# A change to a kernel

A Trainium2 kernel in raw Bass. Each change is traced through the code before it is run; then its result is given, and at the end why.

## The inputs

From the reference program:

~~~python
D_MODEL = 2048
BATCH = 1
SEQ = 256
DEPTH = 1
HEAD_DIM = 128
D_MIX = D_MODEL
POOL_WIDTH = D_MIX // 4
N_POOL_GROUPS = 4
POOL_GROUP_DIM = POOL_WIDTH // N_POOL_GROUPS
POOL_WINDOWS = (2, 4, 8, 16)
ATTN_WIDTH = D_MIX // 2
N_ATTN_HEADS = ATTN_WIDTH // HEAD_DIM
LRU_WIDTH = D_MIX - POOL_WIDTH - ATTN_WIDTH
N_LRU_BLOCKS = 4
LRU_BLOCK_DIM = LRU_WIDTH // N_LRU_BLOCKS
LRU_CONV_WIDTH = 4
LRU_C = 8.0
D_FF = ((8 * D_MODEL // 3 + 255) // 256) * 256
FFN_CONV_WIDTH = 3
Q_BLOCK = 128
N_IN = POOL_WIDTH + 3 * ATTN_WIDTH + N_ATTN_HEADS + 2 * LRU_WIDTH
EPS = 1e-6
DEPTH_2 = 2
CHUNK = 64
N_MEM = 256
N_BRANCH = 4
BRANCH_WIDTH = D_MODEL // 4
N_HEADS = BRANCH_WIDTH // HEAD_DIM
IDX_HEADS = 8
IDX_DIM = 64
TOPK_MAX = 256
ROPE_BASE = 10000.0
W = BRANCH_WIDTH
SPLIT_SIZES = (W, W, W, W, IDX_HEADS * IDX_DIM, IDX_DIM, IDX_HEADS,
               W, W, W, W,
               W, W, W, W,
               W, W,
               N_BRANCH * D_MODEL)
def setup_inputs(seed=0):
    out = dict(first_inputs(seed))
    for name, value in second_inputs(seed + 1).items():
        if name != "x":
            out[name + "_2"] = value
    return out
def setup_inputs(seed=0):
    import zlib
    import numpy as np
    out = dict(_drawn_inputs(seed))
    spreads = {}
    factors = {'lru_conv_b': 4.928,
     'lru_ba': 23.192,
     'lru_bi': 8.0,
     'ffn_conv_b': 7.256,
     'qk_norm_g_2': 8.0,
     'ret_norm_g_2': 5.935,
     'hgrn_norm_g_2': 5.833}
    for name, (base, spread) in spreads.items():
        noise = np.random.default_rng([zlib.crc32(name.encode()), seed]).standard_normal(out[name].shape)
        drawn = base * np.exp(spread * noise) if base else spread * noise
        out[name] = jnp.asarray(drawn.astype(out[name].dtype))
    for name, factor in factors.items():
        out[name] = (out[name] * factor).astype(out[name].dtype)
    return out
~~~

## The kernel

This version passes the check below. Parts that the changes do not touch are left out, as marked.

~~~python
import itertools
from contextlib import ExitStack
import numpy as np
import concourse.bass as bass
from concourse import mybir
F32 = mybir.dt.float32
F32R = mybir.dt.float32r
ALU = mybir.AluOpType
ACT = mybir.ActivationFunctionType
AX = mybir.AxisListType
P = 128
S = 256
TB = S // P
D = 2048
KD = D // P
NW = 512
NB = D // NW
KC = 2
GT = KD // KC
RING = 4
HD = 128
NH = 4
# ... lines 23 to 29 left out
LAYERS = 2
# ... lines 31 to 33 left out
IDX_DIM = 64
# ... lines 35 to 44 left out
SCALE = float(HD) ** -0.5
FRONT = ("mk0", "mk1", "mv0", "y", "p", "q0", "x", "k0", "v0", "q1", "k1", "v1", "o0", "o1", "o2", "o3", "mv1",
# ... lines 47 to 98 left out
class Use:
    def __init__(self, kind, branch, n, first, tiles, acts, dves):
        self.kind, self.branch, self.n, self.first, self.tiles = kind, branch, n, first, tiles
        self.acts, self.dves = acts, dves
        self.end = first + tiles
SECTIONS = ((4, 0, 1, 2, 3), (0, 1, 2, 3), (0, 2, 1, 3), (0, 1))
def layer_uses():
# ... lines 106 to 112 left out
    for kind, branch, n, tiles in order:
        if kind in ("col", "gate"):
            acts += 1
        else:
            dves += 1
        uses.append(Use(kind, branch, n, at, tiles, acts, dves))
# ... lines 119 to 124 stand in the diff
TAKES = {use.end - 1 + RING + (3 if use.first == 0 else 0): use for use in USES if use.kind in ("col", "gate")}
GATE_ACTS = {(use.branch, use.n): use.acts for use in USES if use.kind == "gate"}
T_A, T_B, T_C, T_M, T_OUT = (next(use.first for use in USES if use.branch == b) for b in range(5))
# ... lines 128 to 137 left out
LVEC = {"norm_g": (0, KD), "qk_g": (KD, KD + 4), "ret_g": (KD + 4, KD + 8), "hgrn_g": (KD + 8, KD + 12)}
# ... lines 139 to 152 left out
class Steps:
    def __init__(self, eng, sem):
        self.eng, self.sem, self.base, self.count, self.outer = eng, sem, 0, 0, []
    def __call__(self, ins):
        ins.then_inc(self.sem, 1)
        self.count += 1
    def settle(self):
        self.eng.wait_ge(self.sem, self.base + self.count)
# ... lines 161 to 168 left out
def build(nc, t):
    with ExitStack() as ctx:
        def sb(name, shape, dt=F32):
            return ctx.enter_context(nc.sbuf_tensor(name, shape, dt))
        def sem(name):
# ... lines 174 to 183 left out
        mk_T = sb("mk_T", [P, LAYERS, NH, S])
        mv_at = nc.sbuf_base
        mv = sb("mv", [P, LAYERS, TB, NW])
# ... lines 187 to 195 left out
        pg = [ctx.enter_context(nc.psum_tensor(f"pg{b}", [P, TB, NW], F32)) for b in range(2)]
        pm_all = ctx.enter_context(nc.psum_tensor("pm", [P, 4, NW], F32))
        pm = [pm_all[:, b, :] for b in range(4)]
# ... lines 199 to 213 left out
        def flat(v):
            names = "abcd"[:len(v.shape) - 1]
            return v.rearrange(f"p {' '.join(names)} -> p ({' '.join(names)})")
        def V(name):
            return vec[:, VEC[name][0]:VEC[name][1]]
        def LV(name):
            return lvec[:, LVEC[name][0]:LVEC[name][1]]
# ... lines 221 to 234 left out
        hrs = sc[:, 60:76]
# ... lines 236 to 239 left out
        gq = sc[:, 100:102]
# ... lines 241 to 318 left out
        U = view(0, 5, TB, NW)
        QK2 = view(20, 2, NH, S)
# ... lines 321 to 326 left out
        br_f = view(32, 4, S)
# ... lines 328 to 335 left out
        rows_b = view(28, 2, TB, NW)
        rope_t = view(16, TB, NW)
        PT_b = view(28, NH, TB, S)
        T = [view(0, NH, S), view(16, NH, S), view(20, NH, S), view(24, NH, S)]
        spans = (view(10, NH * S // 4), view(8, NH * S // 2))
        A_c = view(28, NH, TB, S)
        sq_c = view(0, NH * S)
        PT_m = view(24, NH, TB, S)
# ... lines 344 to 354 left out
        def sections_as_scores(kb):
            return view(kb, NH, TB, S)
        vec_in, con_in, late_in, cons1_in, mem1_in, band_in, fw_in, lw_in = map(
            sem, ("vec_in", "con_in", "late_in", "cons1_in", "mem1_in", "band_in", "fw_in", "lw_in"))
        x_in = [sem(f"x_in{tb}") for tb in range(TB)]
        mem_in = [sem(f"mem_in{i}") for i in range(4)]
        ada_in = {i: sem(f"ada_in{i}") for i in sorted({load[0] for n in range(len(BLOCKS)) for load in ada_loads(n)})}
        raw_in = [sem(f"raw_in{i}") for i in range(RING)]
        ffn_ada_in = {i: sem(f"ffn_ada_in{i}") for i in range(14, 19)}
        front_in = [sem(f"front_in{i}") for i in range(RAW_DEEP)]
        out_stored, out_half, last_ready = map(sem, ("out_stored", "out_half", "last_ready"))
        hi_done, lo_done, tile_used = map(sem, ("hi_done", "lo_done", "tile_used"))
        evac_act, evac_dve = map(sem, ("evac_act", "evac_dve"))
        dve_step, act_step = map(sem, ("dve_step", "act_step"))
        section = sem("section")
        waited = sem("waited")
        c_hi_done, c_lo_done, c_hi_used, warm_in = map(sem, ("c_hi_done", "c_lo_done", "c_hi_used", "warm_in"))
        c_in, c_ps, c_ready, ada_used, gate_T, mod_taken, mod2_ready = map(
            sem, ("c_in", "c_ps", "c_ready", "ada_used", "gate_T", "mod_taken", "mod2_ready"))
        hT_hi_done, hm_ready, xr_ready = map(sem, ("hT_hi_done", "hm_ready", "xr_ready"))
        ssq_done, var_done, std_done = map(sem, ("ssq_done", "var_done", "std_done"))
# ... lines 376 to 382 stand in the diff
            sem, ("silu_done", "y_ready", "y_T_ps", "y_T_sb", "y_split"))
        gate_sb, gate_out, gate_in, F_split = map(sem, ("gate_sb", "gate_out", "gate_in", "F_split"))
        lam_in, lam_out = map(sem, ("lam_in", "lam_out"))
        zf_ps, zf_in, zf_out, F_ready, F_ps, F_sb, wf_hi_done, wf_ready = map(
            sem, ("zf_ps", "zf_in", "zf_out", "F_ready", "F_ps", "F_sb", "wf_hi_done", "wf_ready"))
        pool_ps, pool_sb = map(sem, ("pool_ps", "pool_sb"))
        lru_ps, lru_act, lru_dve = map(sem, ("lru_ps", "lru_act", "lru_dve"))
        ff_ps, ff_tap, ff_conv, ff_silu, aT_ready = map(
            sem, ("ff_ps", "ff_tap", "ff_conv", "ff_silu", "aT_ready"))
        small_ps, small_sb, idx_ps, idx_sb, rel_ps, rel_sb, rel_used = map(
            sem, ("small_ps", "small_sb", "idx_ps", "idx_sb", "rel_ps", "rel_sb", "rel_used"))
        rope_done, ret_ps, ret_sb = map(sem, ("rope_done", "ret_ps", "ret_sb"))
        K_ready, K_packed, A_ps, A_sb = map(sem, ("K_ready", "K_packed", "A_ps", "A_sb"))
        merged_ready, mT_ps, mT_hi_done, mT_ready = map(
            sem, ("merged_ready", "mT_ps", "mT_hi_done", "mT_ready"))
        xb_ready, xT_ps, xT_hi_done, hk_ready, rs_ready, fg_in, x_normed = map(
            sem, ("xb_ready", "xT_ps", "xT_hi_done", "hk_ready", "rs_ready", "fg_in", "x_normed"))
        sw_hi_done, sw_ready, smallT_sb = map(sem, ("sw_hi_done", "sw_ready", "smallT_sb"))
# ... lines 401 to 403 left out
        A_FF, A_L, A_PER = 13, 13 + 2 * NFF, IN2 + 16
        V_OUT, V_FF, V_L, V_PER = 2, 2 + NB, 2 + NB + NB * NFF, 16 + NB
        HN0, HN = 2, 4
# ... lines 407 to 436 left out
        AT0, AT = 2, 2
        @block.sync
        def _(sp):
# ... lines 440 to 477 left out
            def tiles(group, count=GT):
# ... lines 479 to 494 left out
        def _(pool):
            pool.wait_ge(hT_ready, P_MIX + GT)
            pool.dma_start(band, t["band"]).then_inc(band_in, 16)
            def gate(h, dest):
# ... lines 499 to 501 left out
                pool.dma_start(dest, gates[h].partition_broadcast(P)).then_inc(gate_in, 16)
            pool.wait_ge(y_ready, 2)
# ... lines 504 to 522 left out
        def _(act):
            def split(group, tiles, first=False):
                for g in tiles:
# ... lines 526 to 528 left out
                    act.activation(w_hi[:, g % RING, :, :].rearrange("p c n -> p (c n)"), raw[:, g % RING, :],
                                   ACT.Copy).then_inc(hi_done, 1)
            def take(group, b, dest, func=ACT.Copy):
                act.wait_ge(tile_used, (group + 1) * GT)
                act.activation(dest, flat(pg[b][:, :, :]), func).then_inc(evac_act, 1)
# ... lines 534 to 536 left out
            def squares(tb, src, out):
                act.activation(out[:, tb, :], src[:, tb, :], ACT.Square, accum_out=ssq[:, tb:tb + 1]
# ... lines 539 to 542 left out
            def head_std(occ, n):
                act.wait_ge(hss_done, occ + 1)
                act.activation(hrs[:, 0:n], hss[:, 0:n], ACT.Sqrt).then_inc(hstd_done, 1)
            def y_transposed(occ, dest, gain=None):
                for q in range(2):
                    act.wait_ge(y_T_ps, occ * 2 + q + 1)
                    for c in range(2):
                        k = 2 * q + c
# ... lines 551 to 556 stand in the diff
                    act.activation(flat(dest[:, 2 * i:2 * i + 2, :]), pm[b][:, :], ACT.Copy,
                                   scale=scale).then_inc(T_sb, 1)
            fed = 0
            front_dest = {"mk0": mk_tok[0], "mk1": mk_tok[1], "mv0": mv[:, 0, :, :], "y": Y_, "p": Zp, "q0": Q1[0],
                          "x": X_, "k0": K1[0], "v0": Zv[0], "q1": Q1[1], "k1": K1[1], "v1": Zv[1],
                          "mv1": mv[:, 1, :, :], "g0": g_tok, "u0": u_tok}
            front_takes = {F_END[u] - 1 + RING: u for u, name in enumerate(FRONT) if name in front_dest}
            def mem_head_squares(l, tb):
                if tb == 0:
                    act.wait_ge(evac_act, F_ACTS[FRONT.index(f"mk{l}")])
# ... lines 567 to 571 left out
            def refill(p, src):
                act.activation(flat(hT_hi[:, 2 * p:2 * p + 2, :]), flat(src), ACT.Copy).then_inc(hT_hi_done, 1)
            def refill_at(g):
# ... lines 575 to 578 left out
                if p in (2, 3):
                    act.wait_ge(y_T_sb, 2)
# ... lines 581 to 597 left out
            def upto(t):
                nonlocal fed
                while fed < t:
# ... lines 601 to 607 left out
                    if u is not None:
                        act.wait_ge(tile_used, F_END[u])
                        name = FRONT[u]
                        if name == "x":
                            for b in range(4):
                                i = act.activation(X_[:, b, :], front_bank(u)[:, b // 2, b % 2 * S:(b % 2 + 1) * S],
                                                   ACT.Identity, bias=V("conv_b")[:, b:b + 1],
                                                   scale=V("conv_w")[:, 4 * b + 3:4 * b + 4])
                            i.then_inc(evac_act, 1)
                        else:
                            act.activation(flat(front_dest[name]), flat(front_bank(u)), ACT.Copy,
                                           scale=SCALE if name in ("q0", "q1") else 1.0).then_inc(evac_act, 1)
# ... lines 620 to 625 left out
            def modulated(p, rows, first):
                n = first + 4 * p
                for c in range(2):
                    k = 2 * p + c
                    act.activation(hT_hi[:, k, :], rows[:, k, :], ACT.Identity, bias=mod[:, n + 2 + c:n + 3 + c],
                                   scale=mod[:, n + c:n + c + 1])
                for c in range(2):
                    k = 2 * p + c
                    i = act.activation(rows[:, k, :], rows[:, k, :], ACT.Identity, bias=mod[:, n + 2 + c:n + 3 + c],
                                       scale=mod[:, n + c:n + c + 1])
# ... lines 636 to 641 left out
            def turned_rows_T(q, first):
                act.wait_ge(rowsT_ps, GT + q + 1)
                src = pm[q % 2].rearrange("p (c s) -> p c s", c=KC)
# ... lines 645 to 652 left out
            def attn_at(t, occ, S_, PT):
                def exp(h):
                    act.wait_ge(max_done, occ * NH + h + 1)
                    for tb in range(TB):
                        i = act.activation(S_[:, h, tb, :], S_[:, h, tb, :], ACT.Exp,
                                           bias=nmax[:, 2 * h + tb:2 * h + tb + 1],
                                           accum_out=psum_of[:, 2 * h + tb:2 * h + tb + 1])
                    i.then_inc(exp_done, 1)
                def probs(h):
                    act.wait_ge(P_T_ps, occ * NH + h + 1)
                    act.activation(flat(PT[h]), pm[h][:, :], ACT.Copy).then_inc(P_T_sb, 1)
                upto(t)
                exp(0)
                upto(t + 1)
                exp(1)
                upto(t + 2)
                exp(2)
                upto(t + 3)
                exp(3)
                probs(0)
                upto(t + 4)
                probs(1)
                upto(t + 5)
                probs(2)
                upto(t + 6)
                probs(3)
# ... lines 679 to 778 left out
            for q in range(2):
                act.wait_ge(pool_ps, q + 3)
                for c in range(2):
                    g = 2 * q + c
                    for tb in range(TB):
                        i = act.activation(ordered(y_pool, tb)[:, g, :],
                                           turned(pm[2 + q].rearrange("p (c s) -> p c s", c=2), tb)[:, c, :], ACT.Copy,
                                           scale=V("pool_scale")[:, g:g + 1])
# ... lines 787 to 882 left out
            act.wait_ge(y_ready, 2)
# ... lines 884 to 890 left out
            def entry(l, n):
                act.wait_ge(xT_ps, l * NB + n + 1)
                gain = gain_0 if l == 0 else LV("norm_g")
                for c in range(4):
                    k = 4 * n + c
                    i = act.activation(hT_hi[:, k, :], pm[n % 2 * 2 + c // 2][:, c % 2 * S:(c % 2 + 1) * S], ACT.Copy,
                                       scale=gain[:, k:k + 1])
# ... lines 898 to 907 left out
            for l in range(LAYERS):
                base = G_LAYER + l * PER_LAYER
                tile0 = base * GT
# ... lines 911 to 917 stand in the diff
                    src = pg[(l * len(USES) + USES.index(use)) % 2]
                    if use.kind == "col":
                        if use.branch and use.n == 0:
                            act.wait_ge(section, end + END_A + use.branch - 1)
                        dest, func = U[:, SECTIONS[use.branch][use.n], :, :], ACT.Copy
                    else:
# ... lines 924 to 927 left out
                        dest, func = sg[:, use.n, :, :], ACT.Sigmoid
                    for tb in range(TB):
                        i = act.activation(dest[:, tb, :], src[:, tb, :], func, scale=rs[:, tb:tb + 1])
                    i.then_inc(evac_act, 1)
                def upto(t):
                    nonlocal fed
                    while fed < t:
                        if l < LAYERS - 1 or fed < LTILES:
                            split((tile0 + fed) // GT, (fed % GT,))
                        use = TAKES.get(fed)
                        fed += 1
                        if use is not None:
                            take_use(use)
                def attn_at(t, occ, S_, PT):
                    def exp(h):
                        act.wait_ge(max_done, occ * NH + h + 1)
                        for tb in range(TB):
                            i = act.activation(S_[:, h, tb, :], S_[:, h, tb, :], ACT.Exp,
                                               bias=nmax[:, 2 * h + tb:2 * h + tb + 1],
                                               accum_out=psum_of[:, 2 * h + tb:2 * h + tb + 1])
                        i.then_inc(exp_done, 1)
                    def probs(h):
                        act.wait_ge(P_T_ps, occ * NH + h + 1)
                        act.activation(flat(PT[:, h, :, :]), pm[h][:, :], ACT.Copy).then_inc(P_T_sb, 1)
                    upto(t)
                    exp(0)
                    upto(t + 1)
                    exp(1)
                    upto(t + 2)
                    exp(2)
                    probs(0)
                    upto(t + 3)
                    exp(3)
                    probs(1)
                    upto(t + 4)
                    probs(2)
                    upto(t + 5)
                    probs(3)
# ... lines 966 to 973 left out
                act.activation(flat(sw_hi), small_w[:, :], ACT.Copy).then_inc(sw_hi_done, 1)
# ... lines 975 to 992 left out
                act.activation(smallT[0:SMALL, :], pm[0][0:SMALL, 0:S], ACT.Copy).then_inc(smallT_sb, 1)
# ... lines 994 to 996 left out
                for tb in range(TB):
                    i = act.activation(small_u[:, tb, :], pm[1][:, tb * SMALL:(tb + 1) * SMALL], ACT.Copy,
                                       scale=rs[:, tb:tb + 1])
                i.then_inc(small_sb, 1)
                upto(T_A + 20)
                for i in range(2):
                    act.wait_ge(idx_ps, l * 3 + i + 1)
                    act.activation(flat(qiT[:, 2 * i:2 * i + 2, :]), pm[i][:, :], ACT.Copy).then_inc(idx_sb, 1)
                act.wait_ge(idx_ps, l * 3 + 3)
                act.activation(kiT, pm[2][:, 0:S], ACT.Copy).then_inc(idx_sb, 1)
                for h in range(IDX_HEADS):
                    upto(T_A + 22 + h // 2)
                    act.wait_ge(rel_ps, l * IDX_HEADS + h + 1)
                    act.activation(flat(rel[:, h, :, :]), pm[h % 4][:, :], ACT.Relu,
                                   scale=float(IDX_DIM) ** -0.5).then_inc(rel_sb, 1)
# ... lines 1012 to 1068 stand in the diff
                        act.wait_ge(section, end + END_M)
                    act.wait_ge(mT_ps, l * NB + n + 1)
                    act.activation(flat(mT_hi[:, 4 * n:4 * n + 4, :]), flat(pm_all[:, n % 2 * 2:n % 2 * 2 + 2, :]),
                                   ACT.Copy).then_inc(mT_hi_done, 1)
# ... lines 1073 to 1080 left out
        def _(pe):
# ... lines 1082 to 1086 left out
            def group(G, b, lhs, piece=None):
                for g in range(GT):
                    if piece is not None:
# ... lines 1090 to 1107 left out
            def transposes(rows, banks, out_sem):
                for q, b in enumerate(banks):
                    for c in range(2):
                        for tb in range(TB):
                            i = pe.transpose(pm[b][:, c * S + tb * P:c * S + (tb + 1) * P],
                                             rows[:, tb, (2 * q + c) * P:(2 * q + c + 1) * P], ident)
                    i.then_inc(out_sem, 1)
# ... lines 1115 to 1128 left out
            def outs(PT, v, causal_=False):
                for tb in range(TB):
                    for h in range(NH):
                        blocks = range(tb + 1) if causal_ else range(TB)
# ... lines 1133 to 1139 left out
            def y_T(occ, rows):
                pe.wait_ge(y_ready, occ + 1)
                transposes(rows, (2, 3), y_T_ps)
# ... lines 1143 to 1146 left out
            done = 0
# ... lines 1148 to 1185 left out
            def attn_at(t, occ, v, keys, forget):
                upto(t)
                pe.wait_ge(evac_act, F_ACTS[FRONT.index(keys)])
                for h in range(NH):
                    for tb in range(TB):
                        out = pm[h][:, tb * S:(tb + 1) * S]
                        pe.matmul(out, Q1[occ][:, h, tb * P:(tb + 1) * P], K1[occ][:, h, :], start=True, stop=False)
                        i = pe.matmul(out, F_pick[:, forget + h:forget + h + 1].to_broadcast([P, P]), F_parts,
                                      start=False, stop=True)
                    i.then_inc(logit_ps, 1)
                for h in range(NH):
                    upto(t + 4 + h)
                    pe.wait_ge(exp_done, occ * NH + h + 1)
                    for sb_ in range(TB):
                        for tb in range(TB):
                            i = pe.transpose(pm[h][:, sb_ * S + tb * P:sb_ * S + (tb + 1) * P],
                                             S1[occ][:, h, tb, sb_ * P:(sb_ + 1) * P], ident)
                    i.then_inc(P_T_ps, 1)
                upto(t + 10)
                pe.wait_ge(P_T_sb, (occ + 1) * NH)
                outs(PT1, v)
# ... lines 1207 to 1328 left out
            def down(G, j, taken):
                pe.wait_ge(aT_ready, j + 1)
                for n in range(NB):
                    pe.wait_ge(evac_dve, V_FF + j * NB + n - 1)
                    pe.wait_ge(evac_act, taken - (1 if n == 0 else 0))
                    short(G, n, (aT_hi, aT_lo))
            pe.wait_ge(hf_done, 2 * GT)
            with pe.Fori(0, NFF - 2) as j:
                g0 = G_FF + 2 + j * 3
                pe.wait_ge(evac_act, A_FF + j * 2 + 1)
# ... lines 1339 to 1346 left out
            pe.wait_ge(evac_act, A_FF + j * 2 + 1)
# ... lines 1348 to 1354 left out
            for n in range(NB):
                pe.wait_ge(evac_dve, V_FF + j * NB + n - 1)
                pe.wait_ge(evac_act, A_FF + j * 2 + (3 if n == 0 else 4))
# ... lines 1358 to 1375 left out
                short(g0 + 3, n, (aT2_hi, aT2_lo), lambda i: entry(0, n - 2) if n >= 2 and i == 0 else None)
            for l in range(LAYERS):
# ... lines 1378 to 1384 stand in the diff
                def upto(t):
                    nonlocal done
                    while done < t:
                        u = USE_AT[done]
                        use = USES[u]
                        j = done - use.first
                        b = (l * len(USES) + u) % 2
                        if j == 0:
                            if u < 2:
                                pe.wait_ge(evac_dve, v0 - 1 + u)
                            elif USES[u - 2].kind in ("col", "gate"):
                                pe.wait_ge(evac_act, evac0 + USES[u - 2].acts)
# ... lines 1397 to 1410 left out
                        pe.wait_ge(lo_done, tile0 + done + 1)
# ... lines 1412 to 1425 left out
                def attn_at(t, occ, qT, kT, S_, PT, v, t_value):
                    upto(t)
                    pe.wait_ge(T_sb, t_value)
                    for h in range(NH):
                        for tb in range(TB):
                            i = pe.matmul(pm[h][:, tb * S:(tb + 1) * S], qT[:, h, tb * P:(tb + 1) * P], kT[:, h, :],
                                          start=True, stop=True)
                        i.then_inc(logit_ps, 1)
                    for h in range(NH):
                        upto(t + 3 + h)
                        pe.wait_ge(exp_done, occ * NH + h + 1)
                        for sb_ in range(TB):
                            for tb in range(TB):
                                i = pe.transpose(pm[h][:, sb_ * S + tb * P:sb_ * S + (tb + 1) * P],
                                                 S_[:, h, tb, sb_ * P:(sb_ + 1) * P], ident)
                        i.then_inc(P_T_ps, 1)
                    upto(t + 9)
                    pe.wait_ge(P_T_sb, (occ + 1) * NH)
                    outs(heads_of(PT), v)
# ... lines 1445 to 1468 left out
                pe.wait_ge(evac_act, evac0 + 1)
                pe.wait_ge(small_sb, l * 3 + 3)
                transposes(U[:, 4, :, :], (0, 1), idx_ps)
# ... lines 1472 to 1474 left out
                for h in range(IDX_HEADS):
# ... lines 1476 to 1483 left out
                        i = pe.matmul(pm[h % 4][:, tb * S:(tb + 1) * S], qiT[half, h // 2, tb * P:(tb + 1) * P],
                                      kiT[half, :], start=True, stop=True)
# ... lines 1486 to 1525 stand in the diff
                        for a in range(TB):
                            for h in range(NH):
                                i = pe.matmul(pm[bank + a][:, h * P:(h + 1) * P], T[0][:, h, a * P:(a + 1) * P],
                                              T[2][:, h, a * P:(a + 1) * P], start=True, stop=True)
                    elif n < LEVELS - 1:
                        pe.wait_ge(K_packed, l * (LEVELS - 2) + n)
                        w = 2 ** (n - 1)
                        for h in range(NH):
                            i = pe.matmul(pm[bank][:, h * P:(h + 1) * P], K_both[:, h, :],
                                          queries_of_both(T[3][:, h, :], w), start=True, stop=True)
                    else:
                        for h in range(NH):
# ... lines 1538 to 1556 stand in the diff
                    if n >= 2:
                        pe.wait_ge(mT_ready, l * NB + n - 1)
                    for c in range(4):
# ... lines 1560 to 1569 left out
        def _(dve):
            step = Steps(dve, dve_step)
            tt, stt, ts = dve.tensor_tensor, dve.scalar_tensor_tensor, dve.tensor_scalar
            def split(group, tiles):
                for g in tiles:
# ... lines 1575 to 1577 left out
            def advance(group, weigh=None):
                for i in range(GT):
                    split(group + (i >= 4), ((i + 4) % GT,))
                    if weigh is not None:
                        weigh(i)
            def split_act(src, hi, lo, sem_):
                step(dve.tensor_copy(hi, src))
                step.settle()
                tt(lo, src, hi.bitcast(F32), ALU.subtract).then_inc(sem_, 1)
# ... lines 1587 to 1602 left out
            def by_head(out, src, scal, n, sem_=None):
                v = lambda a: a.rearrange("p (n d) -> p n d", d=HD)
                i = tt(v(out), v(src), scal.unsqueeze(2).to_broadcast([P, n, HD]), ALU.mult)
                if sem_ is None:
                    step(i)
                    step.settle()
                else:
                    i.then_inc(sem_, 1)
# ... lines 1611 to 1665 left out
            def upto(t):
                nonlocal fed
                while fed < t:
                    g = fed
                    dve.wait_ge(hi_done, g + 1)
                    tt(flat(w_lo[:, g % RING, :, :]), raw_at(g),
                       flat(w_hi[:, g % RING, :, :]).bitcast(F32), ALU.subtract).then_inc(lo_done, 1)
                    if g in outs_at:
                        residual(outs_at[g])
                    for i in weighs.get(g, ()):
                        if i == 0:
                            dve.wait_ge(c_ready, 1)
                        weigh(i)
                    refill_at(g)
                    fed += 1
# ... lines 1681 to 1800 left out
            for k in (2, 1, 0):
                upto(62 - k)
                d = 3 - k
                for b in range(4):
                    src = front_bank(FRONT.index("x"))[:, b // 2, (b % 2) * S:(b % 2 + 1) * S]
# ... lines 1806 to 1911 left out
            def conv(j):
                dve.wait_ge(ff_tap, 2 * j + 2)
                for k in (1, 0):
                    d = 2 - k
                    for m in range(4):
                        src = pm[m // 2][:, (m % 2) * S:(m % 2 + 1) * S]
# ... lines 1918 to 2006 left out
            def entry(l, n):
                dve.wait_ge(xT_hi_done, l * NB + n + 1)
                gain = gain_0 if l == 0 else LV("norm_g")
# ... lines 2010 to 2030 left out
            for l in range(LAYERS):
                base = G_LAYER + l * PER_LAYER
                tile0 = base * GT
                evac0 = A_L + l * A_PER
# ... lines 2035 to 2068 left out
                def upto(t):
                    nonlocal fed
                    while fed < t:
                        if l < LAYERS - 1 or fed < LTILES:
                            split((tile0 + fed) // GT, (fed % GT,))
                        use = ENDS.get(fed - RING)
                        fed += 1
                        if use is not None and use.kind == "branch":
                            merge(use)
                        elif use is not None and use.kind == "out":
                            add_out(use)
                def attn_at(t, occ, S_, mask):
                    for h in range(NH):
                        upto(t + h)
                        dve.wait_ge(logit_ps, occ * NH + h + 1)
                        for tb in range(TB):
                            src = pm[h][:, tb * S:(tb + 1) * S]
                            if mask is not None:
                                step(tt(S_[:, h, tb, :], src, mask[:, tb, :], ALU.add))
                            else:
                                step(dve.tensor_copy(S_[:, h, tb, :], src))
                        step.settle()
                        dve.tensor_reduce(nmax[:, 2 * h:2 * h + 2], S_[:, h, :, :], AX.X, ALU.max,
                                          negate=True).then_inc(max_done, 1)
                    upto(t + 6)
# ... lines 2094 to 2104 stand in the diff
                    tt(yT_lo, br_f, yT_hi.bitcast(F32), ALU.subtract).then_inc(section, 1)
                if l == 0:
                    upto(4)
# ... lines 2108 to 2185 left out
                dve.wait_ge(evac_act, evac0 + 3)
# ... lines 2187 to 2195 left out
                attn_out(4 + l * 8, U[:, 4, :, :])
                upto(T_A + 63)
                branch_out(0, U[:, 4, :, :], U[:, 3, :, :], T_A + 66)
                for tb in range(TB):
                    upto(T_B + 20 + 3 * tb)
                    dve.wait_ge(evac_act, evac0 + 11)
                    heads = lambda v: v.rearrange("p s (h d) -> p s h d", d=HD)
                    u, r = heads(U[:, 0:2, tb, :]), heads(rows_b[:, :, tb, :])
                    a, b_ = (rope_t[:, i, :].rearrange("p (s h d) -> p s h d", s=2, h=NH) for i in range(2))
# ... lines 2205 to 2209 left out
                    upto(T_B + 21 + 3 * tb)
                    step(tt(r[:, :, :, 64:], t1, s_, ALU.mult))
                    step(tt(b_, t2, c_, ALU.mult))
                    upto(T_B + 22 + 3 * tb)
# ... lines 2214 to 2218 left out
                    if tb == 0:
                        step(i)
# ... lines 2221 to 2232 stand in the diff
                dve.memset(PT_b[CHUNK:, :, 0, 0:CHUNK], 0.0).then_inc(ret_sb, 1)
                dve.memset(PT_b[0:CHUNK, :, 1, P + CHUNK:], 0.0).then_inc(ret_sb, 1)
                def normed_rows(n, o, sq_, t):
                    upto(t)
                    for tb in range(TB):
                        dve.wait_ge(o_ps, 4 + l * 8 + 2 * n + tb + 1)
                        step(dve.tensor_copy(o[:, tb, :], pm[tb][:, :]))
                    step.settle()
                    upto(t + 1)
                    step(tt(sq_, flat(o), flat(o), ALU.mult))
                    upto(t + 2)
                    step.settle()
                    step(dve.tensor_reduce(hss[:, 0:8], sq_.rearrange("p (n d) -> p n d", d=HD), AX.X, ALU.add))
                    step.settle()
                    upto(t + 3)
# ... lines 2248 to 2264 stand in the diff
                        d = A_c[:, :, a, a * P:(a + 1) * P]
                        if n == 0:
                            src = pm[a][:, :].rearrange("p (h t) -> p h t", h=NH)
                            step(tt(d, src, ident.unsqueeze(1).to_broadcast([P, NH, P]), ALU.mult))
                        else:
                            w = 2 ** (n - 1)
                            src = pm[n % 2 * 2][:, :].rearrange("p (h a b r) -> p h a b r", h=NH, a=TB, r=w)
                            mask = levels[:, n - 1, a, :].bitcast(mybir.dt.uint32).rearrange("p (b r) -> p b r", r=w)
                            step(dve.copy_predicated(
# ... lines 2274 to 2285 stand in the diff
                    span = products.rearrange("p (b e) -> p b e", e=2)
                    by_block = products.rearrange("p (h a b) -> p h a b", h=NH, a=TB)
                    shape = [P, NH, P // (2 * w), w]
                    for v, late in ((T[0], 0), (T[3], 1)):
                        for a in range(TB):
# ... lines 2291 to 2319 stand in the diff
                    tt(flat(mT_lo[:, 4 * n:4 * n + 4, :]), flat(pm_all[:, n % 2 * 2:n % 2 * 2 + 2, :]),
                       flat(mT_hi[:, 4 * n:4 * n + 4, :]).bitcast(F32), ALU.subtract).then_inc(mT_ready, 1)
# ... lines 2322 to 2440 left out
~~~

## The check

Each version is built for the chip and then run in the instruction-level simulator with its race detector on. The run must end, and the outputs must be finite and agree with the reference within bounds. A version can fail by a data race, a semaphore race, a deadlock, NaN or inf, wrong values, a read of memory that it has not written, or a refusal by the build. The simulator fills memory that was never written with NaN and refuses most reads of bytes that still belong to an earlier tile.

## Change 1, to the kernel above

~~~diff
--- before.py
+++ after.py
@@ -119,6 +119,10 @@
         at += tiles
     assert at == LTILES
     return uses
+QUAD = 32
+TURN = (P // QUAD) ** 2
+TURN_B, TURN_YB, TURN_F, TURN_Q, TURN_YC, TURN_M, TURN_YM, TURNS = (
+    TURN * n for n in (2, 3, 4, 5, 6, 7, 8, 8))
 USES = layer_uses()
 USE_AT = [u for u, use in enumerate(USES) for _ in range(use.tiles)]
 ENDS = {use.end - 1: use for use in USES}
@@ -376,7 +380,7 @@
         rows_ready, rowsT_ps, hf_done, hT_ready = map(sem, ("rows_ready", "rowsT_ps", "hf_done", "hT_ready"))
         hss_done, hstd_done, hn_ready, mem_ss, spl_done = map(
             sem, ("hss_done", "hstd_done", "hn_ready", "mem_ss", "spl_done"))
-        T_ps, T_sb = map(sem, ("T_ps", "T_sb"))
+        T_ps, T_sb, turned_rows = map(sem, ("T_ps", "T_sb", "turned_rows"))
         logit_ps, max_done, exp_done, P_T_ps, P_T_sb, o_ps = map(
             sem, ("logit_ps", "max_done", "exp_done", "P_T_ps", "P_T_sb", "o_ps"))
         silu_done, y_ready, y_T_ps, y_T_sb, y_split = map(
@@ -551,6 +555,12 @@
                         i = act.activation(dest[:, k, :], pm[2 + q][:, c * S:(c + 1) * S], ACT.Copy,
                                            scale=1.0 if gain is None else gain[:, k:k + 1])
                     i.then_inc(y_T_sb, 1)
+            def gain_of_turned(value, dest, gain, done):
+                act.wait_ge(turned_rows, value)
+                for k in range(NH):
+                    i = act.activation(dest[:, k, :], dest[:, k, :], ACT.Copy, scale=gain[:, k:k + 1])
+                    if k % 2:
+                        i.then_inc(done, 1)
             def heads_T(value, banks, dest, scale=1.0):
                 for i, b in enumerate(banks):
                     act.wait_ge(T_ps, value + i + 1)
@@ -911,7 +921,8 @@
                 end = l * PER_END
                 evac0 = A_L + l * A_PER
                 v0 = V_L + l * V_PER
-                tb0 = 4 + l * 14
+                ta0 = 4 + l * 4
+                turn0 = l * TURNS
                 fed = RING if l else 1
                 def take_use(use):
                     act.wait_ge(tile_used, tile0 + use.end)
@@ -1012,57 +1023,49 @@
                 upto(T_A + 45)
                 head_std(HN0 + l * HN, 16)
                 upto(T_A + 50)
-                heads_T(tb0, (0, 1), QK2[:, 0, :, :], scale=gq[:, 0:1])
+                heads_T(ta0, (0, 1), QK2[:, 0, :, :], scale=gq[:, 0:1])
                 upto(T_A + 51)
-                heads_T(tb0 + 2, (2, 3), QK2[:, 1, :, :], scale=LV("qk_g")[:, 1:2])
+                heads_T(ta0 + 2, (2, 3), QK2[:, 1, :, :], scale=LV("qk_g")[:, 1:2])
                 act.wait_ge(evac_act, evac0 + 5)
                 act.activation(flat(U[:, 3, :, :]), flat(U[:, 3, :, :]), ACT.Silu).then_inc(silu_done, 1)
                 attn_at(T_A + 54, AT0 + l * AT, sections_as_scores(0), PT2)
                 upto(T_A + 66)
-                y_transposed(2 + l * 4, br_f)
-                upto(T_B + 28)
-                heads_T(tb0 + 4, (0, 1), QK2[:, 0, :, :])
-                upto(T_B + 29)
-                heads_T(tb0 + 6, (2, 3), QK2[:, 1, :, :])
+                y_transposed(2 + l, br_f)
                 upto(T_B + 36)
                 act.wait_ge(evac_act, evac0 + 13)
                 act.activation(flat(U[:, 3, :, :]), flat(U[:, 3, :, :]), ACT.Silu).then_inc(silu_done, 1)
-                upto(T_B + 38)
+                upto(T_B + 45)
                 head_std(HN0 + l * HN + 1, 8)
-                upto(T_B + 44)
-                y_transposed(2 + l * 4 + 1, br_f, gain=LV("ret_g"))
-                upto(T_C + 14)
-                for q in range(2):
-                    act.wait_ge(T_ps, tb0 + 8 + q + 1)
-                    act.activation(flat(T[1][:, 2 * q:2 * q + 2, :]), pm[q][:, :], ACT.Sigmoid).then_inc(T_sb, 1)
-                upto(T_C + 22)
-                heads_T(tb0 + 10, (2, 3), T[2])
+                upto(T_B + 55)
+                gain_of_turned(turn0 + TURN_YB, br_f, LV("ret_g"), y_T_sb)
+                upto(T_C + 17)
+                act.wait_ge(turned_rows, turn0 + TURN_F)
+                act.activation(flat(T[1]), flat(T[1]), ACT.Sigmoid).then_inc(T_sb, 1)
                 for n in range(1, LEVELS - 1):
                     w = 2 ** (n - 1)
-                    upto(T_C + 22 + 2 * n)
+                    upto(T_C + 25 + 2 * n)
                     act.wait_ge(A_ps, l * LEVELS + n)
                     act.wait_ge(K_ready, l * KEYED + (2 if n == 1 else 4 * n - 4))
                     for a in range(TB):
                         i = act.activation(K_both.rearrange("p h (b e r) -> p h b e r", e=2, r=w)[:, :, :, a, :],
                                            half_of(T[0][:, :, a * P:(a + 1) * P], a, w, 0), ACT.Copy)
                     i.then_inc(K_packed, 1)
-                upto(T_C + 36)
+                upto(T_C + 39)
                 act.wait_ge(evac_act, evac0 + 21)
                 act.activation(flat(U[:, 3, :, :]), flat(U[:, 3, :, :]), ACT.Silu).then_inc(silu_done, 1)
-                upto(T_C + 46)
+                upto(T_C + 49)
                 head_std(HN0 + l * HN + 2, 8)
-                upto(T_C + 52)
-                y_transposed(2 + l * 4 + 2, br_f, gain=LV("hgrn_g"))
+                upto(T_C + 57)
+                gain_of_turned(turn0 + TURN_YC, br_f, LV("hgrn_g"), y_T_sb)
                 upto(T_M + 14)
                 head_std(HN0 + l * HN + 3, 8)
                 upto(T_M + 19)
-                heads_T(tb0 + 12, (0, 1), QK2[:, 0, :, :], scale=gq[:, 1:2])
+                act.wait_ge(turned_rows, turn0 + TURN_M)
+                act.activation(flat(QK2[:, 0, :, :]), flat(QK2[:, 0, :, :]), ACT.Copy, scale=gq[:, 1:2]).then_inc(T_sb, 1)
                 upto(T_M + 20)
                 act.wait_ge(evac_act, evac0 + 27)
                 act.activation(flat(U[:, 1, :, :]), flat(U[:, 1, :, :]), ACT.Silu).then_inc(silu_done, 1)
-                attn_at(T_M + 22, AT0 + l * AT + 1, sections_as_scores(8), PT_m)
-                upto(T_M + 34)
-                y_transposed(2 + l * 4 + 3, br_f)
+                attn_at(T_M + 24, AT0 + l * AT + 1, sections_as_scores(8), PT_m)
                 for n in range(NB):
                     upto(T_Y[3] + 8 + 2 * n)
                     if n == 0:
@@ -1378,7 +1381,8 @@
                 base = G_LAYER + l * PER_LAYER
                 tile0 = base * GT
                 end = l * PER_END
-                tb0 = 4 + l * 14
+                tb0 = 4 + l * 6
+                turn0 = l * TURNS
                 evac0 = A_L + l * A_PER
                 v0 = V_L + l * V_PER
                 done = 0
@@ -1486,40 +1490,28 @@
                     i.then_inc(rel_ps, 1)
                 upto(T_A + 46)
                 pe.wait_ge(rel_sb, (l + 1) * IDX_HEADS)
-                pe.wait_ge(hn_ready, HN0 + l * 2 + 1)
+                pe.wait_ge(hn_ready, HN0 + l + 1)
                 transposes(U[:, 0, :, :], (0, 1), T_ps)
                 transposes(U[:, 1, :, :], (2, 3), T_ps)
                 attn_at(T_A + 49, AT0 + l * AT, QK2[:, 0, :, :], QK2[:, 1, :, :], sections_as_scores(0), PT2,
                         U[:, 2, :, :], tb0 + 4)
                 upto(T_A + 62)
                 y_T(2 + l * 4, U[:, 4, :, :])
-                upto(T_B + 24)
-                pe.wait_ge(rope_done, l + 1)
-                transposes(rows_b[:, 0, :, :], (0, 1), T_ps)
-                transposes(rows_b[:, 1, :, :], (2, 3), T_ps)
-                upto(T_B + 27)
-                pe.wait_ge(T_sb, tb0 + 8)
+                upto(T_B + 34)
+                pe.wait_ge(turned_rows, turn0 + TURN_B)
                 for h in range(NH):
                     pe.matmul(pm[h][:, 0:S], QK2[:, 1, h, 0:P], QK2[:, 0, h, :], start=True, stop=True)
                     pe.matmul(pm[h][:, S + P:], QK2[:, 1, h, P:], QK2[:, 0, h, P:], start=True,
                               stop=True).then_inc(ret_ps, 1)
-                upto(T_B + 31)
+                upto(T_B + 38)
                 pe.wait_ge(ret_sb, (l + 1) * 2)
                 pe.wait_ge(evac_act, evac0 + 12)
                 outs(heads_of(PT_b), U[:, 2, :, :], causal_=True)
-                upto(T_B + 40)
-                y_T(2 + l * 4 + 1, U[:, 0, :, :])
-                upto(T_C + 10)
-                pe.wait_ge(evac_act, evac0 + 18)
-                transposes(U[:, 0, :, :], (0, 1), T_ps)
-                upto(T_C + 18)
-                pe.wait_ge(evac_act, evac0 + 19)
-                transposes(U[:, 2, :, :], (2, 3), T_ps)
-                upto(T_C + 21)
-                pe.wait_ge(T_sb, tb0 + 12)
+                upto(T_C + 24)
+                pe.wait_ge(turned_rows, turn0 + TURN_Q)
                 for n in range(LEVELS):
                     if n:
-                        upto(T_C + 20 + 2 * n)
+                        upto(T_C + 23 + 2 * n)
                     pe.wait_ge(K_ready, l * KEYED + (n + 1 if n < 2 else 4 * n - 2))
                     bank = n % 2 * 2
                     if n == 0:
@@ -1538,19 +1530,12 @@
                             i = pe.matmul(pm[bank][:, h * P:(h + 1) * P], T[0][:, h, 0:P], T[3][:, h, P:],
                                           start=True, stop=True)
                     i.then_inc(A_ps, 1)
-                upto(T_C + 39)
+                upto(T_C + 42)
                 pe.wait_ge(A_sb, l + 1)
                 pe.wait_ge(evac_act, evac0 + 20)
                 outs(heads_of(A_c), U[:, 1, :, :], causal_=True)
-                upto(T_C + 48)
-                y_T(2 + l * 4 + 2, T[2].rearrange("p h s -> p (h s)").rearrange("p (a n) -> p a n", a=TB))
-                upto(T_M + 15)
-                pe.wait_ge(hn_ready, HN0 + l * 2 + 2)
-                transposes(U[:, 0, :, :], (0, 1), T_ps)
-                attn_at(T_M + 17, AT0 + l * AT + 1, QK2[:, 0, :, :], mk_T[:, l, :, :], sections_as_scores(8),
-                        PT_m, mv[:, l, :, :], tb0 + 14)
-                upto(T_M + 30)
-                y_T(2 + l * 4 + 3, U[:, 0, :, :])
+                attn_at(T_M + 19, AT0 + l * AT + 1, QK2[:, 0, :, :], mk_T[:, l, :, :], sections_as_scores(8),
+                        PT_m, mv[:, l, :, :], tb0 + 6)
                 for n in range(NB):
                     upto(T_Y[3] + 4 + 2 * n)
                     pe.wait_ge(merged_ready, l * NB + n + 1)
@@ -2094,11 +2079,29 @@
                     dve.wait_ge(exp_done, (occ + 1) * NH)
                     step(dve.reciprocal(rsum, psum_of))
                     step.settle()
-                def branch_out(n, o, z, t):
+                turn0 = l * TURNS
+                def turn(dest, src, t, tiles):
+                    step.settle()
+                    blocks = P // QUAD
+                    for n in range(TURN):
+                        upto(t + n * tiles // TURN)
+                        i, j = n // blocks, n % blocks
+                        dve.transpose(
+                            dest[QUAD * j:QUAD * (j + 1), :, :].rearrange("p k (a i t) -> p i a k t", a=TB, i=blocks)[:, i],
+                            src[QUAD * i:QUAD * (i + 1), :, :].rearrange("p a (k j c) -> p j a k c", k=NH, j=blocks)[:, j],
+                        ).then_inc(turned_rows, 1)
+                def branch_out(n, o, z, t, value=None):
                     dve.wait_ge(silu_done, l * 4 + n + 1)
-                    tt(flat(o), flat(o), flat(z), ALU.mult).then_inc(y_ready, 1)
+                    if value is None:
+                        tt(flat(o), flat(o), flat(z), ALU.mult).then_inc(y_ready, 1)
+                    else:
+                        step(tt(flat(o), flat(o), flat(z), ALU.mult))
+                        turn(br_f, o, t - 6, 4)
                     upto(t)
-                    dve.wait_ge(y_T_sb, 2 + (l * 4 + n + 1) * 2)
+                    if n < 3:
+                        dve.wait_ge(y_T_sb, 2 + (l * 3 + n + 1) * 2)
+                    else:
+                        dve.wait_ge(turned_rows, turn0 + value)
                     step(dve.tensor_copy(yT_hi, br_f))
                     upto(t + 1)
                     step.settle()
@@ -2221,12 +2224,15 @@
                         step.settle()
                     else:
                         i.then_inc(rope_done, 1)
-                upto(T_B + 31)
+                dve.wait_ge(rope_done, l + 1)
+                for n in range(2):
+                    turn(QK2[:, n, :, :], rows_b[:, n, :, :], T_B + 26 + 6 * n, 6)
+                upto(T_B + 38)
                 for h in range(NH):
                     dve.wait_ge(ret_ps, l * NH + h + 1)
                     step(tt(PT_b[:, h, 0, :].rearrange("p (a t) -> p a t", a=2),
                             pm[h][:, 0:S].rearrange("p (a t) -> p a t", a=2), decay[:, :, h, :], ALU.mult))
-                upto(T_B + 32)
+                upto(T_B + 39)
                 for h in range(NH):
                     step(tt(PT_b[:, h, 1, P:], pm[h][:, S + P:], decay[:, 0, h, :], ALU.mult))
                 step.settle()
@@ -2248,17 +2254,23 @@
                     head_std(HN0 + l * HN + n, 8)
                     by_head(flat(o), flat(o), hrs[:, 0:8], 8)
                     upto(t + 5)
-                normed_rows(1, U[:, 0, :, :], flat(rope_t), T_B + 35)
-                branch_out(1, U[:, 0, :, :], U[:, 3, :, :], T_B + 44)
-                upto(T_C + 14)
-                dve.wait_ge(T_sb, 4 + l * 14 + 10)
+                normed_rows(1, U[:, 0, :, :], flat(rope_t), T_B + 42)
+                branch_out(1, U[:, 0, :, :], U[:, 3, :, :], T_B + 56, TURN_YB)
+                upto(T_C + 13)
+                dve.wait_ge(evac_act, evac0 + 18)
+                turn(T[1], U[:, 0, :, :], T_C + 13, 4)
+                upto(T_C + 18)
+                dve.wait_ge(T_sb, 4 + l * 6 + 5)
                 for h in range(NH):
                     step(ts(T[1][:, h, :], T[1][:, h, :], oml[:, h:h + 1], lbc[:, h:h + 1], ALU.mult, ALU.add))
                 step.settle()
-                upto(T_C + 15)
+                upto(T_C + 19)
                 ts(flat(T[0]), flat(T[1]), -1.0, 1.0, ALU.mult, ALU.add).then_inc(K_ready, 1)
-                upto(T_C + 22)
-                dve.wait_ge(T_sb, 4 + l * 14 + 12)
+                upto(T_C + 21)
+                dve.wait_ge(evac_act, evac0 + 19)
+                turn(T[2], U[:, 2, :, :], T_C + 21, 4)
+                upto(T_C + 25)
+                dve.wait_ge(turned_rows, turn0 + TURN_Q)
                 tt(flat(T[3]), flat(T[2]), flat(T[1]), ALU.mult).then_inc(K_ready, 1)
                 def pick(n):
                     for a in range(TB):
@@ -2274,12 +2286,12 @@
                                 half_of(d, a, w, 1),
                                 mask.unsqueeze(1).to_broadcast([P, NH, P // (2 * w), w]), src[:, :, a, :, :]))
                     step.settle()
-                upto(T_C + 25)
+                upto(T_C + 28)
                 dve.wait_ge(A_ps, l * LEVELS + 1)
                 pick(0)
                 for n in range(2, LEVELS):
                     w = 2 ** (n - 2)
-                    upto(T_C + 22 + 2 * n)
+                    upto(T_C + 25 + 2 * n)
                     dve.wait_ge(A_ps, l * LEVELS + n)
                     dve.wait_ge(K_ready, l * KEYED + 4 * n - 6)
                     products = flat(T[1]) if n == 2 else spans[n % 2][:, 0:NH * S // w]
@@ -2291,29 +2303,30 @@
                             d = half_of(v[:, :, a * P:(a + 1) * P], a, w, late)
                             other = half_of(by_block[:, :, a, :], a, 1, 1 - late)
                             tt(d, d, other.to_broadcast(shape), ALU.mult).then_inc(K_ready, 1)
-                    upto(T_C + 23 + 2 * n)
+                    upto(T_C + 26 + 2 * n)
                     if n < LEVELS - 1:
                         step(tt(spans[(n + 1) % 2][:, 0:NH * S // (2 * w)].unsqueeze(2), span[:, :, 0:1],
                                 span[:, :, 1:2], ALU.mult))
                     pick(n - 1)
-                upto(T_C + 40)
+                upto(T_C + 43)
                 dve.wait_ge(A_ps, (l + 1) * LEVELS)
                 dve.tensor_copy(A_c[:, :, 0, P:], pm[(LEVELS - 1) % 2 * 2][:, :].rearrange("p (h t) -> p h t", h=NH)
                                 ).then_inc(A_sb, 1)
                 o_c = flat(T[2]).rearrange("p (a n) -> p a n", a=TB)
-                normed_rows(2, o_c, sq_c, T_C + 43)
-                branch_out(2, o_c, U[:, 3, :, :], T_C + 52)
+                normed_rows(2, o_c, sq_c, T_C + 46)
+                branch_out(2, o_c, U[:, 3, :, :], T_C + 58, TURN_YC)
                 upto(T_M + 12)
                 dve.wait_ge(evac_act, evac0 + 26)
                 head_squares(flat(U[:, 0, :, :]), flat(view(16, TB, NW)), 0, 8)
                 upto(T_M + 14)
                 head_std(HN0 + l * HN + 3, 8)
-                by_head(flat(U[:, 0, :, :]), flat(U[:, 0, :, :]), hrs[:, 0:8], 8, hn_ready)
-                attn_at(T_M + 21, AT0 + l * AT + 1, sections_as_scores(8), None)
-                upto(T_M + 30)
+                by_head(flat(U[:, 0, :, :]), flat(U[:, 0, :, :]), hrs[:, 0:8], 8)
+                turn(QK2[:, 0, :, :], U[:, 0, :, :], T_M + 15, 4)
+                attn_at(T_M + 23, AT0 + l * AT + 1, sections_as_scores(8), None)
+                upto(T_M + 32)
                 attn_out(4 + l * 8 + 6, U[:, 0, :, :])
-                upto(T_M + 31)
-                branch_out(3, U[:, 0, :, :], U[:, 1, :, :], T_M + 34)
+                upto(T_M + 33)
+                branch_out(3, U[:, 0, :, :], U[:, 1, :, :], T_M + 40, TURN_YM)
                 for n in range(NB):
                     upto(T_Y[3] + 8 + 2 * n)
                     dve.wait_ge(mT_hi_done, l * NB + n + 1)
~~~

### Trace

1. Hunks in diff order.
 - Constants: QUAD=32, TURN=16, and turn totals 32, 48, 64, 80, 96, 112, 128, with TURNS=128.
 - Semaphores: new `turned_rows`.
 - ACT: new `gain_of_turned`; `ta0 = 4 + l*4`, `turn0 = l*128`; y_transposed only for branch 0 with `2 + l`; heads_T of B, C and M replaced.
 - PE: `tb0 = 4 + l*6`, hn_ready wait `HN0 + l + 1`, and the transposes and y_T of branches B, C and M deleted.
 - DVE: new `turn`, `branch_out` with `value`, turns into QK2, br_f, T[1] and T[2], and shifted upto points.

2. Shapes of `turn`. The source slice `"p a (k j c) -> p j a k c"` at [:, j] gives [32, 2, 4, 32]. The destination `"p k (a i t) -> p i a k t"` at [:, i] gives [32, 2, 4, 32]. For n=0, i=j=0; for n=6, i=1, j=2, so source partitions 32..63 and columns k*128+64.. go to destination partitions 64..95 and tokens a*128+32... For n=15, i=j=3. The sixteen block groups cover all of the [128, 4, 256] destination once. The Trainium skill's VectorE page says the Vector transpose works in 32x32 blocks, SBUF to SBUF, which is what is asked. There is one SBUF input per instruction, so the two-input quadrant hazard does not arise.

3. Count of `turned_rows` per layer, following the DVE order. Two QK2 turns give 32 = TURN_B. Branch 1 br_f gives 48 = TURN_YB. T[1] gives 64 = TURN_F, T[2] gives 80 = TURN_Q, branch 2 br_f gives 96 = TURN_YC, M's QK2 gives 112 = TURN_M, and branch 3 br_f gives 128 = TURN_YM = TURNS. Every waiter uses these names with turn0 added. The counts close.

4. Count of `T_sb`. ACT's two heads_T calls give 4, the sigmoid 1 and M's scale 1, so 6 per layer after a front total of 4. PE waits tb0+4 and tb0+6, and DVE waits `4 + l * 6 + 5`. All meet. `T_ps` now rises by 4 per layer, from the two `transposes(..., T_ps)` calls left, and ACT uses ta0 = 4 + l*4 with +2. That closes as well.

5. `hn_ready`. M's by_head lost its `hn_ready` argument and steps instead, so the rise per layer is 1. PE's wait became `HN0 + l * 1 + 1`: 3, then 4. It matches.

6. `y_T_sb`. y_transposed gives 2 for branch 0, and gain_of_turned increments at k=1 and k=3, so 2 each for branches 1 and 2. That is 6 per layer. DVE waits `2 + (l * 3 + n + 1) * 2`. With l=0 and n=0 that is 4, but the front also made two y_transposed calls if occ 0 and 1 both counted there, which would leave 4 before the layers. The old formula had the same base 2 with 2 per branch, so the base follows from the front, whose lines are left out; only the per-layer stride is changed, from 8 to 6, and it matches the increments. Nothing is decided here.

7. `y_T_ps`, `y_ready` and the remaining y_T call. ACT now asks for y_transposed(2 + l): `act.wait_ge(y_T_ps, occ * 2 + q + 1)` gives 5 and 6 in layer 0, and 7 and 8 in layer 1. PE produces 2 per y_T, once per layer, so the ACT side is consistent. Does the PE side agree? The context line is `y_T(2 + l * 4, U[:, 4, :, :])`, unchanged, and its body begins `pe.wait_ge(y_ready, occ + 1)`. Layer 0 asks for y_ready >= 3; layer 1 asks for y_ready >= 7.

8. Who increments `y_ready`? In branch_out only the `value is None` arm has `.then_inc(y_ready, 1)`; the other arm is `step(tt(...))` followed by turn. Calls 1, 2 and 3 pass TURN_YB, TURN_YC and TURN_YM, so only branch 0 increments. The front accounts for occurrences 0 and 1 (`pool.wait_ge(y_ready, 2)`). The deleted calls waited for occurrences up to 2 + l*4 + 3, matching two from the front plus four per layer. The new sequence is 2, then 3 in layer 0, then 4 in layer 1. LAYERS is 2, so layer 1 happens.

9. Could a left-out line supply the missing three? The attention and normalisation paths printed in the layer loop raise other semaphores (o_ps, K_ready, ret_sb, section). The old stride of 4 is fully supplied by the four branch_out calls, each with one increment. An extra layer increment would have made the old waits pass early. Nothing printed supplies 5, 6 and 7.

10. Following it in layer 1: DVE runs branch_out(0), makes y_ready 4, reaches upto(t) and waits on y_T_sb. ACT reaches y_transposed(3) and waits y_T_ps >= 7. PE stands at y_ready >= 7 before its transposes, so y_T_ps stays 6. DVE's later y_ready increments do not exist, and it is blocked in any case. The three engines stand for ever, and the weight ring stops with them.

11. Does layer 0 fail sooner? Taking view units as KiB: br_f is 32..35, PT_b, A_c and rows_b are 28..35, U is 0..19, QK2 is 20..27, T[1] is 16..19, T[2] is 20..23. Turn into br_f for branch 1 overwrites PT_b's upper part, but normed_rows has waited o_ps, so the PE reads are over. Turn T[2] overwrites QK2[0], which the ret matmuls read; the DVE waited ret_ps for every head. T[0] lands on U[0], which the T[1] turn read; ACT's sigmoid waits TURN_F, and the DVE then waits T_sb before writing. M's QK2 turn overwrites o_c, whose last reader was the branch 2 turn, counted by TURN_YC through ACT and y_T_sb. Each closes.

12. PSUM after the deleted waits. The ret matmuls write pm[0..3] after TURN_B, which the DVE reaches only after branch 0's y_T_sb wait, so ACT's reads of pm[2] and pm[3] are finished. The C matmuls follow TURN_Q, after the DVE's normed_rows reads of branch 1. The M logits follow T_sb tb0+6, after the branch 2 reads. No conflict shows.

13. Schedule order in layer 0. Branch 1's turn fills at T_B+50 to T_B+53, ACT waits at T_B+55, and the DVE waits at T_B+56. ACT's tile 54 reuses the slot of tile 50, whose lo_done the DVE has posted by then. No cycle appears in layer 0.

14. Weighing: layer 0 appears sound, and the certain fault is the stale occurrence on PE. The version is expected to stop in layer 1, with PE waiting for y_ready 7 while the reachable value is 4. This is a deadlock on every schedule. The remaining doubt lies in left-out lines.

Verdict before the run: it deadlocks (chance of passing: 4 in 100).

### Result

The version deadlocked.

~~~text
DeadlockException: Deadlock detected!
simulate(): machine quiescent with 56 timeline(s) still parked — deadlock:
  core 0 I-13688: parked on SemWait { wait: SyncWait { sync_type: semaphore, id: 185, ant_name: Some("y_ready"), wait_mode: sem_ge_imm, wait_value: Some(7), wait_reg: None }, receive_overhead_ns: 29 }
  core 0 I-13706:
~~~

## Trying a fix

Steps 7, 8 and 10 of the trace found this fault. The message shows a wait on `y_ready` for 7, which is `occ + 1` with `y_T(2 + l * 4, ...)` at l = 1, while only 4 increments can arrive. The second parked entry is cut. The stride must become one per layer.

~~~diff
--- before.py
+++ after.py
@@ -1497,5 +1497,5 @@
                         U[:, 2, :, :], tb0 + 4)
                 upto(T_A + 62)
-                y_T(2 + l * 4, U[:, 4, :, :])
+                y_T(2 + l, U[:, 4, :, :])
                 upto(T_B + 34)
                 pe.wait_ge(turned_rows, turn0 + TURN_B)
~~~

With `2 + l` the PE waits for `y_ready` 3 and 4, exactly the second front increment plus one for each layer, and `y_T_ps` reaches 6 and 8, as `y_transposed(2 + l, br_f)` asks. Restoring increments on branches 1 to 3 would instead signal rows that PE no longer reads. The new risk is what layer 1 hid: a race between turned data and later writes, or wrong values. The strides of `T_sb`, `hn_ready`, `y_T_sb` and `turned_rows` were recounted and close. Chance of passing: 84 in 100.

The patched version passed the check.

The run confirms that `y_T(2 + l, ...)` clears the deadlock and that no second fault shows in the simulator; the patched version was not run on a chip. It cures the fault: the wait still follows branch 0's product in each layer, and it adds no order and gives up no overlap and no part of the change. No other printed call keeps the old `y_ready` stride.

## Why change 1 failed

The rule comes from the code: a wait for at least a count must not ask for more than the increments that can reach it. Before the change, one `y_ready` increment from each of the four `branch_out` calls supplied the stride of four. A chip would hang too (not run); the Trainium skill's page on debugging hangs names unsatisfiable semaphore waits as a cause.

The trace in hindsight. The forecast of a deadlock was right. Steps 7 and 8 decided it, and step 10 named the parked wait before the run.

Step 6 left the front's `y_T_sb` base open because those lines are left out, and step 9 rested on the printed increments only. The two `y_ready` increments of the front, on which the totals 3 and 4 rest, also stand in left-out lines; the printed `pool.wait_ge(y_ready, 2)` and the old stride point to them. The message supports step 9. The pass of the patched version supports the base in step 6 and the slot, bank and schedule closings of steps 11 to 13, for the simulator only.

To carry over. When a change removes increments from a shared semaphore and renumbers its users, recompute every remaining wait's per-layer stride on each engine, including call sites the diff shows only as context, and evaluate them at the second layer, where a stale stride first shows.
